# A change to a kernel

A Trainium2 kernel in raw Bass. Each change is traced through the code before it is run; then its result is given, and at the end why.

## The inputs

From the reference program:

~~~python
D_MODEL = 1024
BATCH = 1
SEQ = 256
DEPTH = 1
DEC_BATCH = 8
DEC_SEQ = 8
PAST_LEN = 2048
PAGE_SIZE = 128
HEAD_DIM = 64
MIX_WIDTH = D_MODEL
CONV_CH = MIX_WIDTH // 4
CONV_K = 31
NSA_HEADS = MIX_WIDTH // 2 // HEAD_DIM
NSA_KV_HEADS = max(1, NSA_HEADS // 4)
GQA_GROUP = NSA_HEADS // NSA_KV_HEADS
CMP_BLOCK = 64
SEL_BLOCK = 64
N_SEL = 16
WINDOW = 512
Q_BLOCK = 64
FORCE_SCORE = 1e4
RET_HEADS = MIX_WIDTH // 4 // HEAD_DIM
RET_CHUNK = 128
N_EXPERTS = 32
TOP_K = 4
D_FF = D_MODEL
SWIGLU_LIMIT = 7.0
SWIGLU_ALPHA = 1.702
MOE_BLOCK = 128
PLE_DIM = 256
DEEPNORM_ALPHA = (2 * DEPTH) ** 0.25
DEEPNORM_BETA = (8 * DEPTH) ** -0.25
LN_EPS = 1e-5
NEG_INF = -1e30
TINY = 1e-30
COL_CONV = 2 * CONV_CH
COL_Q = NSA_HEADS * HEAD_DIM
COL_KV = 6 * NSA_KV_HEADS * HEAD_DIM
COL_GATE = 3 * NSA_HEADS
COL_RET = 4 * RET_HEADS * HEAD_DIM
IN_COLS = COL_CONV + COL_Q + COL_KV + COL_GATE + COL_RET
kernel_name = 'hybrid_conv_nsa_retention_moe_decoder_step'
~~~

The reference program's inputs, by name, type and shape:

~~~text
x_prompt: float32 [1, 256, 1024]
x_sample: float32 [8, 8, 1024]
p_prompt: float32 [1, 1, 256, 256]
p_sample: float32 [1, 8, 8, 256]
cache_nsa_kv: float32 [1, 160, 128, 4, 2, 64]
cache_win_kv: float32 [1, 8, 512, 2, 2, 64]
state_ret: float32 [1, 8, 4, 64, 64]
state_conv: float32 [1, 8, 30, 256]
page_table: int32 [8, 16]
w_in: float32 [1, 1024, 2840]
w_out: float32 [1, 1024, 1024]
conv_w: float32 [1, 31, 256]
conv_b: float32 [1, 256]
conv_ln_g: float32 [1, 256]
conv_ln_b: float32 [1, 256]
ret_norm_g: float32 [1, 256]
ln1_g: float32 [1, 1024]
ln1_b: float32 [1, 1024]
w_router: float32 [1, 1024, 32]
b_router: float32 [1, 32]
w_up: float32 [1, 32, 1024, 2048]
b_up: float32 [1, 32, 2048]
w_down: float32 [1, 32, 1024, 1024]
b_down: float32 [1, 32, 1024]
w_ple: float32 [1, 256, 1024]
w_plg: float32 [1, 1024, 1024]
ln2_g: float32 [1, 1024]
ln2_b: float32 [1, 1024]
~~~

## The kernel

This version passes the check below. Parts that the changes do not touch are left out, as marked.

~~~python
import math
F = 4
D, NPR, NB, TS = 1024, 256, 8, 8
NSM = NB * TS
NT = NPR + NSM
KT = D // 128
HD, HEADS, KV, GQ = 64, 8, 2, 4
PAST, PAGE = 2048, 128
NPG = PAST // PAGE
WIN = 512
RH, CC, CK = 4, 256, 31
NE, TOPK, FF, PLE = 32, 4, 1024, 256
CAP = 64
ROUNDS = NT // CAP
ALPHA = 2 ** 0.25
EPS, TINY, NEG = 1e-5, 1e-30, -1e30
LIMIT, SALPHA = 7.0, 1.702
MT = [128, 128, 64]
TQ, TCK, TSK, TWK, TRQ, TRK, TA, TG, TCV, TSV, TWV, TGATE, TRV, TRG = 0, 4, 5, 6, 7, 9, 11, 13, 15, 16, 17, 18, 19, 21
NTILE = 23
def const_layout():
    sizes = dict(ident=128, lower=128, ones=128, headsum=128, iota64=64, iota32=32, kdec=RH, kdec_s=RH,
                 cdec=2, cdec_s=2, bmask=NB, tabwin=WIN, tabsel=WIN, chunkbase=4, tabnew=4 * 128,
                 tabcmp=32, pick=4 * 128, headmask=24, distp=384, distcmp=2 * 4)
    late = dict(dmask=RH * 128, dmask_s=RH * 64, qdec=2 * 128, qmask=2 * NB * 64)
    out, ends = {}, []
    for group in (sizes, late):
        at = 0
        for k, n in group.items():
            out[k] = (at, n)
            at += n
        ends.append(at)
    return out, ends[0], ends[1], set(late)
def constants():
# ... lines 35 to 37 left out
    def put(name, a):
        a = np.asarray(a, np.float64).reshape(a.shape[0], -1)
        o, w = lay[name]
        c = retention if name in late else early
        assert a.shape[1] == w, (name, a.shape, w)
        c[:a.shape[0], o:o + w] = a.astype(np.float32)
# ... lines 44 to 47 left out
    r = p
    b2, g, i, t = r // 64, r // 32 % 2, r // 8 % 4, r % 8
    put("headsum", ((b2[:, None] == b2) & (g[:, None] == g) & (t[:, None] == t)) * 1.0)
    put("iota64", np.tile(np.arange(64.0), (128, 1)))
    put("iota32", np.tile(np.arange(32.0), (128, 1)))
    lg = np.log1p(-np.exp2(-5.0 - np.arange(RH)))
    d = p[None, :] - p[:, None]
    put("dmask", np.stack([np.where(d >= 0, np.exp(lg[h] * np.maximum(d, 0)), 0) for h in range(RH)], 1))
    q = np.arange(64)
    ds = q[None, :] - q[:, None]
# ... lines 58 to 75 left out
    for k in range(4):
        ok = (q[None, :] // 8 == (2 * k + b2)[:, None]) & ((q % 8)[None, :] <= t[:, None])
        new.append(np.tile(np.where(ok, -slope[:, None] * (t[:, None] - (q % 8)[None, :]), NEG), (1, 2)))
# ... lines 79 to 116 left out
def build(nc, A, O):
# ... lines 118 to 121 left out
    ALU, ACT, AX = mybir.AluOpType, mybir.ActivationFunctionType, mybir.AxisListType.X
    MUL, ADD, SUB, MAXOP = ALU.mult, ALU.add, ALU.subtract, ALU.max
    JOB = jobs()
    LAY, NCONST, NLATE, LATE = const_layout()
    TE, VE, SE, GE = nc.tensor, nc.vector, nc.scalar, nc.gpsimd
    ctx = ExitStack()
    with ctx:
        def sem(name):
            return ctx.enter_context(nc.semaphore(name))
        def many(name, n):
            return [sem(f"{name}{k}") for k in range(n)]
        SIZE = 52960
        arena = ctx.enter_context(nc.sbuf_tensor("arena", [128, SIZE], f32))
        page_ids = ctx.enter_context(nc.sbuf_tensor("page_ids", [1, NB * NPG], i32))
        items_i = ctx.enter_context(nc.sbuf_tensor("items_i", [1, 1], i32))
        top_i = ctx.enter_context(nc.sbuf_tensor("top_i", [128, 3, 8], u32))
        conv_w = ctx.enter_context(nc.sbuf_tensor("conv_w", [128, 2, CK + 1], f32))
        psum = ctx.enter_context(nc.psum_tensor("psum", [128, 8, 512], f32))
        def split(a, dims):
            if len(dims) == 1:
                return a
            names = "abcd"[:len(dims)]
            return a.rearrange(f"p ({' '.join(names)}) -> p {' '.join(names)}",
                               **{x: d for x, d in zip(names, dims)})
        class Cut:
            def __init__(self, at, end):
                self.at, self.end = at, end
            def take(self, *dims):
                a = arena[:, self.at:self.at + math.prod(dims)]
                self.at += math.prod(dims)
                assert self.at <= self.end, (dims, self.at, self.end)
                return split(a, dims)
        SLOT = 2048
        U0 = 12 * SLOT
        C0 = U0 + NTILE * NT
# ... lines 157 to 167 left out
        uT = Cut(U0, C0).take(NTILE, NT)
        early_sb = arena[:, C0:C0 + NCONST]
        def const(name, *dims):
            o, n = LAY[name]
            return split((late_sb if name in LATE else early_sb)[:, o:o + n], dims or (n,))
        ident, ones = const("ident"), const("ones")
        rc = Cut(R0, M0)
        kvR = rc.take(3, 6, 128)
        gateR = rc.take(3, 24)
        rvR, rgR, rkR = rc.take(3, 256), rc.take(3, 256), rc.take(3, 256)
# ... lines 178 to 183 left out
        PT = xc.take(22, 128)
# ... lines 185 to 196 left out
        gsig, gs, gtmp = sm.take(3, 24), sm.take(4, 3), split(PT[:, 0, 0:96], (4, 24))
# ... lines 198 to 203 left out
        S, Qbd, Vnew = su.take(2688), su.take(NB, 64), su.take(128)
# ... lines 205 to 207 left out
        retR, convR, sig = ru.take(3, 256), ru.take(3, 256), ru.take(3, 256)
# ... lines 209 to 213 left out
        ec = Cut(X0, SIZE)
        wr, br, pT = ec.take(KT, NE), ec.take(NE), ec.take(2, NT)
        bup = ec.take(NE, 16)
        NI = ROUNDS * NE
        rank_all, gate_all = ec.take(3, NI + 8), ec.take(3, NI + 8)
        Mk, G = ec.take(3, NE), ec.take(3, NE)
        lg, etmp, top8, idxf, g4 = ec.take(NE), ec.take(NE), ec.take(8), ec.take(8), ec.take(8)
        r1 = ec.take(8)
        stats2, mv2, rstd2 = ec.take(2, 6), ec.take(2), ec.take(1)
        P, PG, PGT = ec.take(3, CAP), ec.take(3, 128), ec.take(384)
        xg, hu, y = ec.take(KT, CAP), ec.take(2 * FF), ec.take(D)
        gg, uu, ee, act_sb = ec.take(8, CAP), ec.take(8, CAP), ec.take(8, CAP), ec.take(8, CAP)
        bdn = hu[:, 0:D]
        sg = hu[:, D:2 * D]
        GTs = y[:, 0:NT]
        assert ec.at <= SIZE
        bank_full, bank_free = many("bank_full", 8), many("bank_free", 8)
# ... lines 231 to 233 left out
        sin_in, xrow_in, ln1_in, ln2_in, moe_in = sem("sin_in"), sem("xrow_in"), sem("ln1_in"), sem("ln2_in"), sem("moe_in")
        vnew_in = sem("vnew_in")
        conv_e, conv_ready = sem("conv_e"), sem("conv_ready")
        gate_e, gsig_ready, qbd_ready = sem("gate_e"), sem("gsig_ready"), sem("qbd_ready")
        means_ready, cmp_max, cmp_exp, pcm_ready = sem("means_ready"), sem("cmp_max"), sem("cmp_exp"), sem("pcm_ready")
        pgc_ready = sem("pgc_ready")
        s_max, s_exp, s_fac, s_scaled = sem("s_max"), sem("s_exp"), sem("s_fac"), sem("s_scaled")
# ... lines 241 to 243 left out
        ret_e, ret_done, convn_in, conv_sig, mix_ready = sem("ret_e"), sem("ret_done"), sem("convn_in"), sem("conv_sig"), sem("mix_ready")
# ... lines 245 to 248 left out
        P_ready, PG_ready, gathered, xg_ready = sem("P_ready"), sem("PG_ready"), sem("gathered"), sem("xg_ready")
        up_done, hu_ready, PG_turned, PGT_ready = sem("up_done"), sem("hu_ready"), sem("PG_turned"), sem("PGT_ready")
        hu_turned, g_ready, e_ready, act_ready = sem("hu_turned"), sem("g_ready"), sem("e_ready"), sem("act_ready")
# ... lines 252 to 255 left out
        def bank(job):
            return JOB[job] % 8
        def ps(job):
            return psum[:, bank(job), :]
        def full(eng, job):
            eng.wait_ge(bank_full[bank(job)], JOB[job] // 8 + 1)
        def freed(eng, job):
            eng.wait_ge(bank_free[bank(job)], JOB[job] // 8 + 1)
        def open_bank(pe, job):
            if JOB[job] >= 8:
                pe.wait_ge(bank_free[bank(job)], JOB[job] // 8)
        def steps(eng, s, start=0):
            n = [0]
            def seen(ins):
                n[0] += 1
                ins.then_inc(s, 1)
                eng.wait_ge(s, start + n[0])
            seen.count = n
            return seen
        CONV_STEPS = 2 * 2 * (1 + 2 * (CK - 1))
        NSLOPE = [-(2.0 ** -(hh + 1)) for hh in range(HEADS)]
# ... lines 277 to 281 left out
            def tile_load(j):
                if j >= 4:
                    full(sp, ("proj", j - 4))
                sp.dma_start(w_in[:, j % 4], A["w_in"][j]).then_inc(w_in_here[j % 4], 16)
            def batch_load(b):
                if b >= 3:
                    full(sp, ("o", (b - 3) // 2))
                with sp.Fori(0, NPG) as k:
                    page = sp.value_load(page_ids[0:1, bass.ds(k + b * NPG, 1)], min_val=0, max_val=A["pages"].shape[0] - 1)
                    dst = wslot[:, (b % 3) * 4:(b % 3) * 4 + 4, :].rearrange("p a b -> p (a b)")
                    sp.dma_start(dst[:, bass.ds(k * 512, 512)],
                                 A["pages"][bass.ds(page, 1), :, :].rearrange("a p n -> (a p) n")).then_inc(kv_here[b % 3], 16)
                sp.dma_start(win[:, b % 3], A["windows"][b]).then_inc(kv_here[b % 3], 16)
# ... lines 295 to 326 left out
            def weights(e, c):
                if c < 8:
                    src = up[e, c] if isinstance(e, int) else up[bass.ds(e, 1), c].rearrange("e p n -> (e p) n")
                    return sp.dma_start(wslot[:, c], src).then_inc(w_here[c], 16)
                dst = wslot[:, c].rearrange("p (a n) -> p a n", a=2)
                src = down[e, c - 8] if isinstance(e, int) else down[bass.ds(e, 1), c - 8].rearrange("e p a n -> (e p) a n")
                return sp.dma_start(dst, src).then_inc(w_here[c], 16)
# ... lines 334 to 343 left out
            def item_loads(i, e):
                for c in range(12):
                    if c == 7:
                        sp.wait_ge(up_done, i * 4)
                    else:
                        sp.wait_ge(w_used[c], i)
                    weights(e, c)
# ... lines 351 to 359 left out
        def _(pe):
            def mm(out, lhsT, rhs, start, stop):
                return TE.matmul(out, lhsT, rhs, start=start, stop=stop, skip_group_check=True)
            def turn(out, in_):
                return TE.transpose(out, in_, ident[0:in_.shape[0], 0:in_.shape[0]])
            def close(ins, job):
                ins.then_inc(bank_full[bank(job)], 1)
            def tok(m):
                return slice(m * 128, m * 128 + MT[m])
# ... lines 369 to 379 left out
            for m in range(3):
                for what, tiles in (("rowsA", (TCK, TCV, TSK, TSV)), ("rowsB", (TWK, TWV, TGATE)),
# ... lines 382 to 384 left out
                    for n, t in enumerate(tiles):
                        K = 24 if t == TGATE else 128
                        last = turn(ps(job)[0:MT[m], n * 128:n * 128 + K], uT[0:K, t, tok(m)])
                    close(last, job)
            open_bank(pe, ("gates",))
            pe.wait_ge(gsig_ready, 2)
            for p in range(4):
                last = mm(ps(("gates",))[:, 24 * p:24 * p + 24], const("pick", 4, 128)[0:64, p], gsig[0:64, 2], True, True)
            close(last, ("gates",))
            pe.wait_ge(qbd_ready, 1)
            for p in range(4):
                slot = [(2 * p + b2) % 3 for b2 in range(2)]
# ... lines 397 to 411 left out
                close(mm(ps(job)[:, 0:32], const("headsum"), pcm, True, True), job)
# ... lines 413 to 459 left out
            def prompt_scores(qi, hh):
                i, g = hh % 4, hh // 4
                gp = slice(g * 64, g * 64 + 64)
                Kq = 128 * (qi + 1)
                job = ("ps", qi, hh)
                open_bank(pe, job)
                q = uT[gp, TQ + i, qi * 128:qi * 128 + 128]
                mm(ps(job)[:, 0:Kq], q, uT[gp, TSK, 0:Kq], True, True)
                close(mm(ps(job)[:, 256:256 + Kq], q, uT[gp, TWK, 0:Kq], True, True), job)
# ... lines 469 to 516 left out
            def head(hh):
                return slice((hh % 2) * 64, (hh % 2) * 64 + 64)
            for c in range(3):
                M = MT[c]
# ... lines 521 to 648 left out
            def gather(i1):
                pe.wait_ge(P_ready, i1)
                for k in range(KT):
                    for m in range(3):
                        last = mm(psum[:, 6, k * CAP:(k + 1) * CAP], h[0:MT[m], m, k * 128:k * 128 + 128],
                                  P[0:MT[m], m], m == 0, m == 2)
                last.then_inc(gathered, 1)
            def scatter(i):
                pe.wait_ge(y_ready, i + 1)
                pe.wait_ge(PGT_ready, i + 1)
                for n in range(6):
                    m, c = n // 2, n % 2
                    if n >= 2:
                        pe.wait_ge(added, i * 6 + (n - 1))
                    mm(psum[:, 6 + c, :], PGT[0:CAP, m * 128:m * 128 + 128], y[0:CAP, c * 512:c * 512 + 512], True, True)\
                        .then_inc(scattered, 1)
# ... lines 665 to 668 left out
            with pe.Fori(0, ROUNDS) as r:
                with pe.If(n_items > r * NE):
                    with pe.Fori(0, NE) as e:
# ... lines 672 to 685 left out
                            last = turn(psum[:, 7, tok(m)], PG[0:MT[m], m])
                        last.then_inc(PG_turned, 1)
                        pe.wait_ge(hu_ready, i * 4 + 4)
                        gather(i + 2)
                        for s in range(2):
                            for j in range(8):
                                cols = hu[0:CAP, 2 * j * 128 + s:2 * (j + 1) * 128:2]
                                last = turn(psum[:, 4 + s, j * CAP:(j + 1) * CAP], cols)
                        last.then_inc(hu_turned, 1)
                        pe.wait_ge(act_ready, i + 1)
                        for j in range(8):
                            if j % 2 == 0:
                                pe.wait_ge(w_here[8 + j // 2], i * 16 + 16)
                            for c in range(2):
                                at = (j % 2) * D + c * 512
# ... lines 701 to 705 left out
        def _(act):
            seen = steps(act, act_step)
            def root(n, v):
                act.wait_ge(var_ready, n + 1)
                SE.activation(v, v, ACT.Sqrt).then_inc(std_ready, 1)
            def take(job, *pairs):
                full(act, job)
                for dst, src in pairs:
                    last = SE.activation(dst, src, ACT.Copy)
                last.then_inc(bank_free[bank(job)], 1)
# ... lines 716 to 719 left out
            for j in range(0, NTILE, 2):
                full(act, ("proj", j))
                scale = 0.125 if j in (TQ, TQ + 1, TQ + 2, TQ + 3, TRK, TRK + 1) else 1.0
                SE.activation(uT[:, j], ps(("proj", j))[:, 0:NT], ACT.Copy, scale=scale).then_inc(bank_free[bank(("proj", j))], 1)
            freed(act, ("proj", TG))
            freed(act, ("proj", TG + 1))
            SE.activation(uT[:, TG:TG + 2], uT[:, TG:TG + 2], ACT.Exp, scale=-1.0).then_inc(conv_e, 1)
            for m in range(3):
                M = MT[m]
                b = ps(("rowsB", m))
                take(("rowsB", m), (kvR[0:M, m, 4:6], b[0:M, 0:256].rearrange("p (a b) -> p a b", a=2)),
                     (gateR[0:M, m], b[0:M, 256:280]))
                freed(act, ("rowsB", m))
                SE.activation(gsig[0:M, m], gateR[0:M, m], ACT.Exp, scale=-1.0).then_inc(gate_e, 1)
                take(("rowsD", m), (rkR[0:M, m], ps(("rowsD", m))[0:M, 0:256]))
            freed(act, ("rowsA", 2))
            full(act, ("rowsD", 2))
# ... lines 737 to 758 left out
                def soften(n):
                    for b2 in range(2):
                        act.wait_ge(p_max, 2 * n + b2 + 1)
                        Kq = 128 * (n // 8 + 1)
                        SE.activation(Sp[:, n % 4, b2, 0:Kq], Sp[:, n % 4, b2, 0:Kq], ACT.Exp, bias=nmxp[:, n % 4, b2:b2 + 1],
                                      accum_out=sump[:, n % 4, b2:b2 + 1]).then_inc(p_exp, 1)
                def scale_p(n):
                    act.wait_ge(p_fac, n + 1)
                    Kq = 128 * (n // 8 + 1)
                    seen(SE.activation(Sp[:, n % 4, 0, 0:Kq], Sp[:, n % 4, 0, 0:Kq], ACT.Copy, scale=facp[:, n % 4, 0:1]))
                    SE.activation(Sp[:, n % 4, 1, 0:Kq], Sp[:, n % 4, 1, 0:Kq], ACT.Copy, scale=facp[:, n % 4, 1:2]).then_inc(p_scaled, 1)
# ... lines 770 to 781 left out
                        soften(qi * 8 + 2 * i + 3)
            full(act, ("po", 1, 3))
            freed(act, ("rowsC", 2))
            SE.activation(sig[:, 0:2], rgR[:, 0:2], ACT.Exp, scale=-1.0).then_inc(ret_e, 1)
            SE.activation(sig[0:64, 2], rgR[0:64, 2], ACT.Exp, scale=-1.0).then_inc(ret_e, 1)
            for m in range(3):
                root(m, rstd[0:MT[m]])
            for m in range(3):
                root(3 + m, rstd[0:MT[m], 0:1])
            for m in range(3):
                act.wait_ge(convn_in, m + 1)
                M = MT[m]
                SE.activation(sig[0:M, m], convR[0:M, m], ACT.Exp, scale=-1.0).then_inc(conv_sig, 1)
            for m in range(3):
                root(6 + m, rstd2[0:MT[m]])
            for m in range(3):
                M = MT[m]
                act.wait_ge(top_ready, m + 1)
                SE.activation(g4[0:M, 0:4], top8[0:M, 0:4], ACT.Exp, bias=r1[0:M, 0:1], accum_out=r1[0:M, 1:2]).then_inc(top_exp, 1)
            for m in range(3):
                M = MT[m]
                for c in range(2):
                    job = ("plg", m, c)
                    full(act, job)
                    if m or c:
                        freed(act, ("ple", m, 0) if c else ("ple", m - 1, 1))
                    SE.activation(sg[0:M, 0:512], ps(job)[0:M], ACT.Exp, scale=-1.0).then_inc(bank_free[bank(job)], 1)
            def gathered_copy(i1):
                act.wait_ge(gathered, i1)
                SE.activation(xg, psum[:, 6, :].rearrange("p (k n) -> p k n", k=KT), ACT.Copy).then_inc(xg_ready, 1)
            gathered_copy(1)
            act.wait_ge(items_ready, 1)
            n_items = act.value_load(items_i[0:1, 0:1], min_val=NE, max_val=NI)
            with act.Fori(0, ROUNDS) as r:
                with act.If(n_items > r * NE):
                    with act.Fori(0, NE) as e:
                        i = r * NE + e
                        for n in range(4):
                            act.wait_ge(up_done, i * 4 + (n + 1))
                            SE.activation(hu[0:CAP, n * 512:n * 512 + 512], psum[0:CAP, n, :], ACT.Copy).then_inc(hu_ready, 1)
                        act.wait_ge(PG_turned, i + 1)
                        SE.activation(PGT[0:CAP, 0:NT], psum[0:CAP, 7, 0:NT], ACT.Copy).then_inc(PGT_ready, 1)
                        act.wait_ge(g_ready, i + 1)
                        SE.activation(ee, gg, ACT.Exp, scale=-SALPHA).then_inc(e_ready, 1)
                        gathered_copy(i + 2)
                        act.wait_ge(w_used[11], i + 1)
                        SE.activation(y[0:CAP].rearrange("p (c n) -> p c n", c=2), psum[0:CAP, 4:6, :], ACT.Copy).then_inc(y_ready, 1)
            for m in range(3):
                root(9 + m, rstd2[0:MT[m]])
        @block.vector
        def _(dve):
            seen = steps(dve, dve_step)
            def take(job, *pairs):
                full(dve, job)
                for dst, src in pairs:
                    last = VE.tensor_copy(dst, src)
                last.then_inc(bank_free[bank(job)], 1)
                freed(dve, job)
            def sigmoid_of(e):
                seen(VE.tensor_scalar(e, e, 1.0, None, ADD))
                seen(VE.reciprocal(e, e))
            roots = [0]
            def inverse_root(seen, out, var):
                roots[0] += 1
                VE.tensor_scalar(out, var, EPS, None, ADD).then_inc(var_ready, 1)
                dve.wait_ge(std_ready, roots[0])
                seen(VE.reciprocal(out, out))
            def normed(seen, src, dst, n, width, mvt, stt, rs):
                for k in range(n):
                    w = width // n
                    seen(VE.bn_stats(stt[:, k], src[:, k * w:(k + 1) * w]))
                seen(VE.bn_aggr(mvt, stt[:, 0:n]))
                inverse_root(seen, rs, mvt[:, 1:2])
                seen(VE.tensor_scalar(dst, src, mvt[:, 0:1], rs, SUB, MUL))
# ... lines 856 to 858 left out
            for j in range(1, NTILE, 2):
                full(dve, ("proj", j))
                scale = 0.125 if j in (TQ, TQ + 1, TQ + 2, TQ + 3, TRK, TRK + 1) else 1.0
                VE.tensor_scalar(uT[:, j], ps(("proj", j))[:, 0:NT], scale, None, MUL).then_inc(bank_free[bank(("proj", j))], 1)
            seen(VE.memset(score[:, 0:1], 1e4))
            seen(VE.memset(score[:, 31:33], 1e4))
            dve.wait_ge(conv_e, 1)
            sigmoid_of(uT[:, TG:TG + 2])
            freed(dve, ("proj", TA))
            freed(dve, ("proj", TA + 1))
            dve.wait_ge(conv_in, 48)
# ... lines 870 to 874 left out
            for m in range(3):
                M = MT[m]
                a, c = ps(("rowsA", m)), ps(("rowsC", m))
                take(("rowsA", m), (kvR[0:M, m, 0:4], a[0:M].rearrange("p (a b) -> p a b", a=4)))
                take(("rowsC", m), (rvR[0:M, m], c[0:M, 0:256]), (rgR[0:M, m], c[0:M, 256:512]))
            dve.wait_ge(gate_e, 3)
            seen(VE.tensor_scalar(gsig[:, 0:2], gsig[:, 0:2], 1.0, None, ADD))
            seen(VE.tensor_scalar(gsig[0:64, 2], gsig[0:64, 2], 1.0, None, ADD))
            VE.reciprocal(gsig[:, 0:2], gsig[:, 0:2]).then_inc(gsig_ready, 1)
            VE.reciprocal(gsig[0:64, 2], gsig[0:64, 2]).then_inc(gsig_ready, 1)
            for kind, t in enumerate((TCK, TCV)):
                seen(VE.tensor_reduce(cmp_p[:, kind], uT[:, t, 0:NPR].rearrange("p (n s) -> p n s", s=64), AX, ADD))
            VE.tensor_scalar(cmp_p, cmp_p, 1.0 / 64, None, MUL).then_inc(pmean_ready, 1)
# ... lines 888 to 993 left out
            def prompt_factor(n):
                qi, hh = n // 8, (n % 8) // 2 + 4 * (n % 2)
                dve.wait_ge(p_exp, 2 * n + 2)
                f = facp[:, n % 4]
                seen(VE.tensor_scalar(f, sump[:, n % 4], TINY, None, MAXOP))
                seen(VE.reciprocal(f, f))
                VE.tensor_tensor(f, f, gsig[:, qi, 3 * hh + 1:3 * hh + 3], MUL).then_inc(p_fac, 1)
# ... lines 1001 to 1039 left out
            def heads(a):
                return a.rearrange("p (h e) -> p h e", h=RH)
            def weigh(c, decay):
                M = MT[c]
                for z in range(2):
                    job = ("att", c, z)
                    full(dve, job)
                    VE.tensor_tensor(attT[0:M, z::2, 0:M], ps(job)[0:M].rearrange("p (h e) -> p h e", h=RH)[:, z::2, 0:M],
                                     decay[0:M, z::2], MUL).then_inc(bank_free[bank(job)], 1)
            def take_ro(c):
                M = MT[c]
                for z in range(2):
                    job = ("ro", c, z)
                    take(job, (heads(retR[0:M, c])[:, z::2], heads(ps(job)[0:M, 0:256])[:, z::2]))
# ... lines 1054 to 1056 left out
                VE.tensor_tensor(heads(kd), heads(rkR[:, c]), const("kdec").unsqueeze(2).to_broadcast([128, RH, 64]), MUL)\
# ... lines 1058 to 1072 left out
            VE.tensor_tensor(heads(kd[0:64]), heads(rkR[0:64, 2]), const("kdec_s")[0:64].unsqueeze(2).to_broadcast([64, RH, 64]), MUL)
# ... lines 1074 to 1089 left out
            for hp in range(2):
                job = ("rS_s", hp)
                full(dve, job)
                VE.scalar_tensor_tensor(out=s_in[:, hp], in0=s_in[:, hp], scalar=const("cdec_s")[:, hp:hp + 1],
                                        in1=ps(job).rearrange("p (b e) -> p b e", b=NB), op0=MUL, op1=ADD)\
                    .then_inc(bank_free[bank(job)], 1)
            dve.wait_ge(vec_in, 16)
            dve.wait_ge(ret_e, 2)
            for m in range(3):
                M = MT[m]
                sigmoid_of(sig[0:M, m])
                seen(VE.tensor_tensor(sig[0:M, m], sig[0:M, m], rgR[0:M, m], MUL))
                for hh in range(RH):
                    seen(VE.bn_stats(stats[0:M, hh], retR[0:M, m, hh * 64:hh * 64 + 64]))
# ... lines 1104 to 1116 left out
            for m in range(3):
                M = MT[m]
                take(("cv", m), (convR[0:M, m], ps(("cv", m))[0:M, 0:256]))
                normed(seen, convR[0:M, m], convR[0:M, m], 1, CC, mv[0:M, 0], stats[0:M], rstd[0:M, 0:1])
                seen(VE.tensor_tensor(convR[0:M, m], convR[0:M, m], vecs[0:M, 0], MUL))
                VE.tensor_tensor(convR[0:M, m], convR[0:M, m], vecs[0:M, 1], ADD).then_inc(convn_in, 1)
            for m in range(3):
                M = MT[m]
                dve.wait_ge(conv_sig, m + 1)
                sigmoid_of(sig[0:M, m])
                VE.tensor_tensor(convR[0:M, m], convR[0:M, m], sig[0:M, m], MUL).then_inc(mix_ready, 1)
            for m in range(3):
                M, job = MT[m], ("mx", m)
# ... lines 1130 to 1135 left out
            for m in range(3):
                M = MT[m]
# ... lines 1138 to 1148 left out
            for m in range(3):
                for c in range(2):
                    job = ("hT", m, c)
                    M = MT[m]
                    take(job, (hT[:, 4 * c:4 * c + 4, m * 128:m * 128 + M], ps(job).rearrange("p (k n) -> p k n", k=4)[:, :, 0:M]))
            dve.wait_ge(moe_in, 16 * 5)
            for m in range(3):
# ... lines 1156 to 1161 left out
                seen(VE.tensor_copy(idxf[0:M], top_i[0:M, m, :]))
                VE.tensor_scalar(r1[0:M, 0:1], top8[0:M, 0:1], -1.0, None, MUL).then_inc(top_ready, 1)
                seen(VE.memset(Mk[0:M, m], 0.0))
                seen(VE.memset(G[0:M, m], 0.0))
                for k in range(TOPK):
                    last = VE.scalar_tensor_tensor(out=Mk[0:M, m], in0=const("iota32")[0:M], scalar=idxf[0:M, k:k + 1], in1=Mk[0:M, m],
                                                   op0=ALU.is_equal, op1=ADD)
                    if k < TOPK - 1:
                        seen(last)
                last.then_inc(mask_ready, 1)
                dve.wait_ge(top_exp, m + 1)
                seen(VE.reciprocal(r1[0:M, 2:3], r1[0:M, 1:2]))
                seen(VE.tensor_scalar(g4[0:M, 0:4], g4[0:M, 0:4], r1[0:M, 2:3], None, MUL))
                for k in range(TOPK):
                    seen(VE.tensor_scalar(etmp[0:M], const("iota32")[0:M], idxf[0:M, k:k + 1], g4[0:M, k:k + 1], ALU.is_equal, MUL))
                    seen(VE.tensor_tensor(G[0:M, m], G[0:M, m], etmp[0:M], ADD))
            for m in range(3):
                M = MT[m]
                for c in range(2):
                    cols = slice(c * 512, c * 512 + 512)
                    freed(dve, ("plg", m, c))
                    s = sg[0:M, 0:512]
                    sigmoid_of(s)
                    job = ("ple", m, c)
                    full(dve, job)
                    VE.tensor_tensor(acc[0:M, m, cols], s, ps(job)[0:M], MUL).then_inc(bank_free[bank(job)], 1)
                    freed(dve, job)
                    seen(VE.scalar_tensor_tensor(out=acc[0:M, m, cols], in0=h[0:M, m, cols], scalar=ALPHA,
# ... lines 1190 to 1203 left out
            full(dve, job)
            VE.tensor_reduce(r1[:, 3:4], ps(job)[:, 0:NE], AX, MAXOP).then_inc(bank_free[bank(job)], 1)
            freed(dve, job)
            seen(VE.tensor_scalar(lg[:, 0:ROUNDS], const("iota64")[:, 0:ROUNDS], float(CAP), r1[:, 3:4], MUL, ALU.is_lt))
            seen(VE.tensor_reduce(r1[:, 4:5], lg[:, 0:ROUNDS], AX, ADD))
            seen(VE.tensor_scalar(r1[:, 4:5], r1[:, 4:5], float(NE), None, MUL))
            VE.tensor_copy(items_i[0:1, 0:1], r1[0:1, 4:5]).then_inc(items_ready, 1)
            take(("GT",), (GTs[0:NE], ps(("GT",))[0:NE, 0:NT]))
            for m in range(3):
                M = MT[m]
# ... lines 1214 to 1219 left out
            def choose(seen, out, i, gated):
                for m in range(3):
                    M = MT[m]
                    if gated:
                        last = VE.tensor_scalar(out[0:M, m, 0:CAP], const("iota64")[0:M], rank_all[0:M, m, bass.ds(i, 1)],
                                                gate_all[0:M, m, bass.ds(i, 1)], ALU.is_equal, MUL)
                    else:
                        last = VE.tensor_scalar(out[0:M, m], const("iota64")[0:M], rank_all[0:M, m, bass.ds(i, 1)],
                                                None, ALU.is_equal)
                return last
            seen(VE.memset(PG[:, :, CAP:], 0.0))
            choose(seen, P, 0, False).then_inc(P_ready, 1)
            VE.memset(y[0:CAP], 0.0).then_inc(y_ready, 1)
            VE.memset(PGT[0:CAP], 0.0).then_inc(PGT_ready, 1)
            dve.wait_ge(items_ready, 1)
            n_items = dve.value_load(items_i[0:1, 0:1], min_val=NE, max_val=NI)
            LINKS = 4
            def add_item(i, n):
                m, c = n // 2, n % 2
                dve.wait_ge(scattered, i * 6 + (n + 1))
                a = acc[0:MT[m], m, c * 512:c * 512 + 512]
                VE.tensor_tensor(a, a, psum[0:MT[m], 6 + c, :], ADD).then_inc(added, 1)
            with dve.Fori(0, ROUNDS) as r:
                with dve.If(n_items > r * NE):
                    with dve.Fori(0, NE) as e:
                        i = r * NE + e
                        lseen = steps(dve, dve_loop, i * LINKS)
                        dve.wait_ge(gathered, i + 1)
                        choose(lseen, PG, i, True).then_inc(PG_ready, 1)
                        choose(lseen, P, i + 1, False).then_inc(P_ready, 1)
                        for n in range(6):
                            add_item(i, n)
                        dve.wait_ge(hu_turned, i + 1)
                        b = bup[:, bass.ds(e, 1)].rearrange("p a (s j) -> p (a s) j", s=2)
                        gp_, up_ = (psum[:, 4 + s, :].rearrange("p (j n) -> p j n", j=8) for s in range(2))
                        lseen(VE.tensor_tensor(gg, gp_, b[:, 0].unsqueeze(2).to_broadcast([128, 8, CAP]), ADD))
                        VE.tensor_scalar(gg, gg, LIMIT, None, ALU.min).then_inc(g_ready, 1)
                        lseen(VE.tensor_tensor(uu, up_, b[:, 1].unsqueeze(2).to_broadcast([128, 8, CAP]), ADD))
                        VE.tensor_scalar(uu, uu, LIMIT, -LIMIT, ALU.min, MAXOP)
                        dve.wait_ge(e_ready, i + 1)
                        lseen(VE.tensor_scalar(ee, ee, 1.0, None, ADD))
                        VE.reciprocal(ee, ee)
                        lseen(VE.scalar_tensor_tensor(out=uu, in0=uu, scalar=1.0, in1=gg, op0=ADD, op1=MUL))
                        VE.tensor_tensor(act_sb, uu, ee, MUL).then_inc(act_ready, 1)
                        assert lseen.count[0] == LINKS
            dve.wait_ge(added, n_items * 6)
            for n in range(6):
# ... lines 1267 to 1269 left out
            for m in range(3):
                M = MT[m]
# ... lines 1272 to 1332 left out
    cols = [q[:, :, i].reshape(D, 128) for i in range(4)] + [kv[:, 0], kv[:, 2], kv[:, 4]]
    cols += [at["rq"], at["rk"], at["a"], at["g"], kv[:, 1], kv[:, 3], kv[:, 5], at["gate"], np.zeros((D, 104), w.dtype), at["rv"], at["rg"]]
    cols = np.concatenate(cols, 1)
# ... lines 1336 to 1346 left out
    def ktiles(m):
        return m.reshape(-1, 128, m.shape[1]).transpose(1, 0, 2)
    def spread(v):
        return np.broadcast_to(v, (128,) + v.shape)
# ... lines 1351 to 1365 left out
OUTPUTS = dict(y=(NT, D), nsa_p=(NPR, 4, 128), nsa_s=(NSM, 4, 128), win_p=(NPR, 2, 128), win_s=(NB, WIN, 256),
               ret_p=(128, 2, 64), ret_s=(128, 2, NB, 64), conv_p=(128, 2, CK - 1), conv_s=(128, 2, NB, CK - 1))
def kernel(**inputs):
# ... lines 1369 to 1374 left out
    A = {k: nc.dram_tensor(f"in_{k}", v.shape, mybir.dt.from_np(v.dtype), kind="ExternalInput").ap() for k, v in arrays.items()}
    O = {k: nc.dram_tensor(f"out_{k}", s, mybir.dt.float32, kind="ExternalOutput").ap() for k, s in OUTPUTS.items()}
# ... lines 1377 to 1388 left out
~~~

## The check

Each version is built for the chip and then run in the instruction-level simulator with its race detector on. The run must end, and the outputs must be finite and agree with the reference within bounds. A version can fail by a data race, a semaphore race, a deadlock, NaN or inf, wrong values, a read of memory that it has not written, or a refusal by the build. The simulator fills memory that was never written with NaN and refuses most reads of bytes that still belong to an earlier tile.

## Change 1, to the kernel above

~~~diff
--- before.py
+++ after.py
@@ -10,8 +10,8 @@
 WIN = 512
 RH, CC, CK = 4, 256, 31
 NE, TOPK, FF, PLE = 32, 4, 1024, 256
-CAP = 64
-ROUNDS = NT // CAP
+CAP = 128
+ROUNDS = -(-NT // CAP)
 ALPHA = 2 ** 0.25
 EPS, TINY, NEG = 1e-5, 1e-30, -1e30
 LIMIT, SALPHA = 7.0, 1.702
@@ -19,7 +19,7 @@
 TQ, TCK, TSK, TWK, TRQ, TRK, TA, TG, TCV, TSV, TWV, TGATE, TRV, TRG = 0, 4, 5, 6, 7, 9, 11, 13, 15, 16, 17, 18, 19, 21
 NTILE = 23
 def const_layout():
-    sizes = dict(ident=128, lower=128, ones=128, headsum=128, iota64=64, iota32=32, kdec=RH, kdec_s=RH,
+    sizes = dict(ident=128, lower=128, ones=128, headsum=128, iota=128, kdec=RH, kdec_s=RH,
                  cdec=2, cdec_s=2, bmask=NB, tabwin=WIN, tabsel=WIN, chunkbase=4, tabnew=4 * 128,
                  tabcmp=32, pick=4 * 128, headmask=24, distp=384, distcmp=2 * 4)
     late = dict(dmask=RH * 128, dmask_s=RH * 64, qdec=2 * 128, qmask=2 * NB * 64)
@@ -48,8 +48,7 @@
     r = p
     b2, g, i, t = r // 64, r // 32 % 2, r // 8 % 4, r % 8
     put("headsum", ((b2[:, None] == b2) & (g[:, None] == g) & (t[:, None] == t)) * 1.0)
-    put("iota64", np.tile(np.arange(64.0), (128, 1)))
-    put("iota32", np.tile(np.arange(32.0), (128, 1)))
+    put("iota", np.tile(np.arange(128.0), (128, 1)))
     lg = np.log1p(-np.exp2(-5.0 - np.arange(RH)))
     d = p[None, :] - p[:, None]
     put("dmask", np.stack([np.where(d >= 0, np.exp(lg[h] * np.maximum(d, 0)), 0) for h in range(RH)], 1))
@@ -220,9 +219,10 @@
         lg, etmp, top8, idxf, g4 = ec.take(NE), ec.take(NE), ec.take(8), ec.take(8), ec.take(8)
         r1 = ec.take(8)
         stats2, mv2, rstd2 = ec.take(2, 6), ec.take(2), ec.take(1)
-        P, PG, PGT = ec.take(3, CAP), ec.take(3, 128), ec.take(384)
+        P, PG, PGT = ec.take(3, CAP), ec.take(3, CAP), ec.take(384)
         xg, hu, y = ec.take(KT, CAP), ec.take(2 * FF), ec.take(D)
-        gg, uu, ee, act_sb = ec.take(8, CAP), ec.take(8, CAP), ec.take(8, CAP), ec.take(8, CAP)
+        gg, uu = ec.take(8, CAP), ec.take(8, CAP)
+        act_sb = Cut(U0 + 6 * D, C0).take(8, CAP)
         bdn = hu[:, 0:D]
         sg = hu[:, D:2 * D]
         GTs = y[:, 0:NT]
@@ -234,7 +234,7 @@
         sin_in, xrow_in, ln1_in, ln2_in, moe_in = sem("sin_in"), sem("xrow_in"), sem("ln1_in"), sem("ln2_in"), sem("moe_in")
         vnew_in = sem("vnew_in")
         conv_e, conv_ready = sem("conv_e"), sem("conv_ready")
-        gate_e, gsig_ready, qbd_ready = sem("gate_e"), sem("gsig_ready"), sem("qbd_ready")
+        gsig_ready, qbd_ready = sem("gsig_ready"), sem("qbd_ready")
         means_ready, cmp_max, cmp_exp, pcm_ready = sem("means_ready"), sem("cmp_max"), sem("cmp_exp"), sem("pcm_ready")
         pgc_ready = sem("pgc_ready")
         s_max, s_exp, s_fac, s_scaled = sem("s_max"), sem("s_exp"), sem("s_fac"), sem("s_scaled")
@@ -387,7 +387,7 @@
                         last = turn(ps(job)[0:MT[m], n * 128:n * 128 + K], uT[0:K, t, tok(m)])
                     close(last, job)
             open_bank(pe, ("gates",))
-            pe.wait_ge(gsig_ready, 2)
+            pe.wait_ge(gsig_ready, 3)
             for p in range(4):
                 last = mm(ps(("gates",))[:, 24 * p:24 * p + 24], const("pick", 4, 128)[0:64, p], gsig[0:64, 2], True, True)
             close(last, ("gates",))
@@ -650,7 +650,7 @@
                 pe.wait_ge(P_ready, i1)
                 for k in range(KT):
                     for m in range(3):
-                        last = mm(psum[:, 6, k * CAP:(k + 1) * CAP], h[0:MT[m], m, k * 128:k * 128 + 128],
+                        last = mm(psum[:, 6 + k // 4, (k % 4) * CAP:(k % 4 + 1) * CAP], h[0:MT[m], m, k * 128:k * 128 + 128],
                                   P[0:MT[m], m], m == 0, m == 2)
                 last.then_inc(gathered, 1)
             def scatter(i):
@@ -686,14 +686,16 @@
                             last = turn(psum[:, 7, tok(m)], PG[0:MT[m], m])
                         last.then_inc(PG_turned, 1)
                         pe.wait_ge(hu_ready, i * 4 + 4)
+                        for half_ in range(2):
+                            for s in range(2):
+                                for j in range(4 * half_, 4 * half_ + 4):
+                                    cols = hu[:, 2 * j * 128 + s:2 * (j + 1) * 128:2]
+                                    last = turn(psum[:, 2 * half_ + s, (j % 4) * CAP:(j % 4 + 1) * CAP], cols)
+                            last.then_inc(hu_turned, 1)
                         gather(i + 2)
-                        for s in range(2):
-                            for j in range(8):
-                                cols = hu[0:CAP, 2 * j * 128 + s:2 * (j + 1) * 128:2]
-                                last = turn(psum[:, 4 + s, j * CAP:(j + 1) * CAP], cols)
-                        last.then_inc(hu_turned, 1)
-                        pe.wait_ge(act_ready, i + 1)
                         for j in range(8):
+                            if j % 4 == 0:
+                                pe.wait_ge(act_ready, i * 2 + (j // 4 + 1))
                             if j % 2 == 0:
                                 pe.wait_ge(w_here[8 + j // 2], i * 16 + 16)
                             for c in range(2):
@@ -723,14 +725,14 @@
                 SE.activation(uT[:, j], ps(("proj", j))[:, 0:NT], ACT.Copy, scale=scale).then_inc(bank_free[bank(("proj", j))], 1)
             freed(act, ("proj", TG))
             freed(act, ("proj", TG + 1))
-            SE.activation(uT[:, TG:TG + 2], uT[:, TG:TG + 2], ACT.Exp, scale=-1.0).then_inc(conv_e, 1)
+            SE.activation(uT[:, TG:TG + 2], uT[:, TG:TG + 2], ACT.Sigmoid).then_inc(conv_e, 1)
             for m in range(3):
                 M = MT[m]
                 b = ps(("rowsB", m))
                 take(("rowsB", m), (kvR[0:M, m, 4:6], b[0:M, 0:256].rearrange("p (a b) -> p a b", a=2)),
                      (gateR[0:M, m], b[0:M, 256:280]))
                 freed(act, ("rowsB", m))
-                SE.activation(gsig[0:M, m], gateR[0:M, m], ACT.Exp, scale=-1.0).then_inc(gate_e, 1)
+                SE.activation(gsig[0:M, m], gateR[0:M, m], ACT.Sigmoid).then_inc(gsig_ready, 1)
                 take(("rowsD", m), (rkR[0:M, m], ps(("rowsD", m))[0:M, 0:256]))
             freed(act, ("rowsA", 2))
             full(act, ("rowsD", 2))
@@ -782,8 +784,8 @@
                         soften(qi * 8 + 2 * i + 3)
             full(act, ("po", 1, 3))
             freed(act, ("rowsC", 2))
-            SE.activation(sig[:, 0:2], rgR[:, 0:2], ACT.Exp, scale=-1.0).then_inc(ret_e, 1)
-            SE.activation(sig[0:64, 2], rgR[0:64, 2], ACT.Exp, scale=-1.0).then_inc(ret_e, 1)
+            SE.activation(sig[:, 0:2], rgR[:, 0:2], ACT.Sigmoid).then_inc(ret_e, 1)
+            SE.activation(sig[0:64, 2], rgR[0:64, 2], ACT.Sigmoid).then_inc(ret_e, 1)
             for m in range(3):
                 root(m, rstd[0:MT[m]])
             for m in range(3):
@@ -791,7 +793,7 @@
             for m in range(3):
                 act.wait_ge(convn_in, m + 1)
                 M = MT[m]
-                SE.activation(sig[0:M, m], convR[0:M, m], ACT.Exp, scale=-1.0).then_inc(conv_sig, 1)
+                SE.activation(sig[0:M, m], convR[0:M, m], ACT.Sigmoid).then_inc(conv_sig, 1)
             for m in range(3):
                 root(6 + m, rstd2[0:MT[m]])
             for m in range(3):
@@ -805,10 +807,10 @@
                     full(act, job)
                     if m or c:
                         freed(act, ("ple", m, 0) if c else ("ple", m - 1, 1))
-                    SE.activation(sg[0:M, 0:512], ps(job)[0:M], ACT.Exp, scale=-1.0).then_inc(bank_free[bank(job)], 1)
+                    SE.activation(sg[0:M, 0:512], ps(job)[0:M], ACT.Sigmoid).then_inc(bank_free[bank(job)], 1)
             def gathered_copy(i1):
                 act.wait_ge(gathered, i1)
-                SE.activation(xg, psum[:, 6, :].rearrange("p (k n) -> p k n", k=KT), ACT.Copy).then_inc(xg_ready, 1)
+                SE.activation(xg.rearrange("p (a k) n -> p a (k n)", a=2), psum[:, 6:8, :], ACT.Copy).then_inc(xg_ready, 1)
             gathered_copy(1)
             act.wait_ge(items_ready, 1)
             n_items = act.value_load(items_i[0:1, 0:1], min_val=NE, max_val=NI)
@@ -821,8 +823,10 @@
                             SE.activation(hu[0:CAP, n * 512:n * 512 + 512], psum[0:CAP, n, :], ACT.Copy).then_inc(hu_ready, 1)
                         act.wait_ge(PG_turned, i + 1)
                         SE.activation(PGT[0:CAP, 0:NT], psum[0:CAP, 7, 0:NT], ACT.Copy).then_inc(PGT_ready, 1)
-                        act.wait_ge(g_ready, i + 1)
-                        SE.activation(ee, gg, ACT.Exp, scale=-SALPHA).then_inc(e_ready, 1)
+                        for half_ in range(2):
+                            act.wait_ge(g_ready, i * 2 + (half_ + 1))
+                            js = slice(4 * half_, 4 * half_ + 4)
+                            SE.activation(act_sb[:, js], gg[:, js], ACT.Sigmoid, scale=SALPHA).then_inc(e_ready, 1)
                         gathered_copy(i + 2)
                         act.wait_ge(w_used[11], i + 1)
                         SE.activation(y[0:CAP].rearrange("p (c n) -> p c n", c=2), psum[0:CAP, 4:6, :], ACT.Copy).then_inc(y_ready, 1)
@@ -837,9 +841,6 @@
                     last = VE.tensor_copy(dst, src)
                 last.then_inc(bank_free[bank(job)], 1)
                 freed(dve, job)
-            def sigmoid_of(e):
-                seen(VE.tensor_scalar(e, e, 1.0, None, ADD))
-                seen(VE.reciprocal(e, e))
             roots = [0]
             def inverse_root(seen, out, var):
                 roots[0] += 1
@@ -863,7 +864,6 @@
             seen(VE.memset(score[:, 0:1], 1e4))
             seen(VE.memset(score[:, 31:33], 1e4))
             dve.wait_ge(conv_e, 1)
-            sigmoid_of(uT[:, TG:TG + 2])
             freed(dve, ("proj", TA))
             freed(dve, ("proj", TA + 1))
             dve.wait_ge(conv_in, 48)
@@ -877,11 +877,6 @@
                 a, c = ps(("rowsA", m)), ps(("rowsC", m))
                 take(("rowsA", m), (kvR[0:M, m, 0:4], a[0:M].rearrange("p (a b) -> p a b", a=4)))
                 take(("rowsC", m), (rvR[0:M, m], c[0:M, 0:256]), (rgR[0:M, m], c[0:M, 256:512]))
-            dve.wait_ge(gate_e, 3)
-            seen(VE.tensor_scalar(gsig[:, 0:2], gsig[:, 0:2], 1.0, None, ADD))
-            seen(VE.tensor_scalar(gsig[0:64, 2], gsig[0:64, 2], 1.0, None, ADD))
-            VE.reciprocal(gsig[:, 0:2], gsig[:, 0:2]).then_inc(gsig_ready, 1)
-            VE.reciprocal(gsig[0:64, 2], gsig[0:64, 2]).then_inc(gsig_ready, 1)
             for kind, t in enumerate((TCK, TCV)):
                 seen(VE.tensor_reduce(cmp_p[:, kind], uT[:, t, 0:NPR].rearrange("p (n s) -> p n s", s=64), AX, ADD))
             VE.tensor_scalar(cmp_p, cmp_p, 1.0 / 64, None, MUL).then_inc(pmean_ready, 1)
@@ -1097,7 +1092,6 @@
             dve.wait_ge(ret_e, 2)
             for m in range(3):
                 M = MT[m]
-                sigmoid_of(sig[0:M, m])
                 seen(VE.tensor_tensor(sig[0:M, m], sig[0:M, m], rgR[0:M, m], MUL))
                 for hh in range(RH):
                     seen(VE.bn_stats(stats[0:M, hh], retR[0:M, m, hh * 64:hh * 64 + 64]))
@@ -1123,7 +1117,6 @@
             for m in range(3):
                 M = MT[m]
                 dve.wait_ge(conv_sig, m + 1)
-                sigmoid_of(sig[0:M, m])
                 VE.tensor_tensor(convR[0:M, m], convR[0:M, m], sig[0:M, m], MUL).then_inc(mix_ready, 1)
             for m in range(3):
                 M, job = MT[m], ("mx", m)
@@ -1164,7 +1157,7 @@
                 seen(VE.memset(Mk[0:M, m], 0.0))
                 seen(VE.memset(G[0:M, m], 0.0))
                 for k in range(TOPK):
-                    last = VE.scalar_tensor_tensor(out=Mk[0:M, m], in0=const("iota32")[0:M], scalar=idxf[0:M, k:k + 1], in1=Mk[0:M, m],
+                    last = VE.scalar_tensor_tensor(out=Mk[0:M, m], in0=const("iota")[0:M, 0:NE], scalar=idxf[0:M, k:k + 1], in1=Mk[0:M, m],
                                                    op0=ALU.is_equal, op1=ADD)
                     if k < TOPK - 1:
                         seen(last)
@@ -1173,7 +1166,7 @@
                 seen(VE.reciprocal(r1[0:M, 2:3], r1[0:M, 1:2]))
                 seen(VE.tensor_scalar(g4[0:M, 0:4], g4[0:M, 0:4], r1[0:M, 2:3], None, MUL))
                 for k in range(TOPK):
-                    seen(VE.tensor_scalar(etmp[0:M], const("iota32")[0:M], idxf[0:M, k:k + 1], g4[0:M, k:k + 1], ALU.is_equal, MUL))
+                    seen(VE.tensor_scalar(etmp[0:M], const("iota")[0:M, 0:NE], idxf[0:M, k:k + 1], g4[0:M, k:k + 1], ALU.is_equal, MUL))
                     seen(VE.tensor_tensor(G[0:M, m], G[0:M, m], etmp[0:M], ADD))
             for m in range(3):
                 M = MT[m]
@@ -1181,7 +1174,6 @@
                     cols = slice(c * 512, c * 512 + 512)
                     freed(dve, ("plg", m, c))
                     s = sg[0:M, 0:512]
-                    sigmoid_of(s)
                     job = ("ple", m, c)
                     full(dve, job)
                     VE.tensor_tensor(acc[0:M, m, cols], s, ps(job)[0:M], MUL).then_inc(bank_free[bank(job)], 1)
@@ -1204,7 +1196,7 @@
             full(dve, job)
             VE.tensor_reduce(r1[:, 3:4], ps(job)[:, 0:NE], AX, MAXOP).then_inc(bank_free[bank(job)], 1)
             freed(dve, job)
-            seen(VE.tensor_scalar(lg[:, 0:ROUNDS], const("iota64")[:, 0:ROUNDS], float(CAP), r1[:, 3:4], MUL, ALU.is_lt))
+            seen(VE.tensor_scalar(lg[:, 0:ROUNDS], const("iota")[:, 0:ROUNDS], float(CAP), r1[:, 3:4], MUL, ALU.is_lt))
             seen(VE.tensor_reduce(r1[:, 4:5], lg[:, 0:ROUNDS], AX, ADD))
             seen(VE.tensor_scalar(r1[:, 4:5], r1[:, 4:5], float(NE), None, MUL))
             VE.tensor_copy(items_i[0:1, 0:1], r1[0:1, 4:5]).then_inc(items_ready, 1)
@@ -1221,19 +1213,18 @@
                 for m in range(3):
                     M = MT[m]
                     if gated:
-                        last = VE.tensor_scalar(out[0:M, m, 0:CAP], const("iota64")[0:M], rank_all[0:M, m, bass.ds(i, 1)],
+                        last = VE.tensor_scalar(out[0:M, m, 0:CAP], const("iota")[0:M], rank_all[0:M, m, bass.ds(i, 1)],
                                                 gate_all[0:M, m, bass.ds(i, 1)], ALU.is_equal, MUL)
                     else:
-                        last = VE.tensor_scalar(out[0:M, m], const("iota64")[0:M], rank_all[0:M, m, bass.ds(i, 1)],
+                        last = VE.tensor_scalar(out[0:M, m], const("iota")[0:M], rank_all[0:M, m, bass.ds(i, 1)],
                                                 None, ALU.is_equal)
                 return last
-            seen(VE.memset(PG[:, :, CAP:], 0.0))
             choose(seen, P, 0, False).then_inc(P_ready, 1)
             VE.memset(y[0:CAP], 0.0).then_inc(y_ready, 1)
             VE.memset(PGT[0:CAP], 0.0).then_inc(PGT_ready, 1)
             dve.wait_ge(items_ready, 1)
             n_items = dve.value_load(items_i[0:1, 0:1], min_val=NE, max_val=NI)
-            LINKS = 4
+            LINKS = 8
             def add_item(i, n):
                 m, c = n // 2, n % 2
                 dve.wait_ge(scattered, i * 6 + (n + 1))
@@ -1249,18 +1240,19 @@
                         choose(lseen, P, i + 1, False).then_inc(P_ready, 1)
                         for n in range(6):
                             add_item(i, n)
-                        dve.wait_ge(hu_turned, i + 1)
-                        b = bup[:, bass.ds(e, 1)].rearrange("p a (s j) -> p (a s) j", s=2)
-                        gp_, up_ = (psum[:, 4 + s, :].rearrange("p (j n) -> p j n", j=8) for s in range(2))
-                        lseen(VE.tensor_tensor(gg, gp_, b[:, 0].unsqueeze(2).to_broadcast([128, 8, CAP]), ADD))
-                        VE.tensor_scalar(gg, gg, LIMIT, None, ALU.min).then_inc(g_ready, 1)
-                        lseen(VE.tensor_tensor(uu, up_, b[:, 1].unsqueeze(2).to_broadcast([128, 8, CAP]), ADD))
-                        VE.tensor_scalar(uu, uu, LIMIT, -LIMIT, ALU.min, MAXOP)
-                        dve.wait_ge(e_ready, i + 1)
-                        lseen(VE.tensor_scalar(ee, ee, 1.0, None, ADD))
-                        VE.reciprocal(ee, ee)
-                        lseen(VE.scalar_tensor_tensor(out=uu, in0=uu, scalar=1.0, in1=gg, op0=ADD, op1=MUL))
-                        VE.tensor_tensor(act_sb, uu, ee, MUL).then_inc(act_ready, 1)
+                        bias = bup[:, bass.ds(e, 1)].rearrange("p a (s j) -> p (a s) j", s=2)
+                        for half_ in range(2):
+                            js = slice(4 * half_, 4 * half_ + 4)
+                            g_t, u_t = (psum[:, 2 * half_ + s, :].rearrange("p (j n) -> p j n", j=4) for s in range(2))
+                            gate, up_, sg_ = gg[:, js], uu[:, js], act_sb[:, js]
+                            dve.wait_ge(hu_turned, i * 2 + (half_ + 1))
+                            lseen(VE.tensor_tensor(gate, g_t, bias[:, 0, js].unsqueeze(2).to_broadcast([128, 4, CAP]), ADD))
+                            VE.tensor_scalar(gate, gate, LIMIT, None, ALU.min).then_inc(g_ready, 1)
+                            lseen(VE.tensor_tensor(up_, u_t, bias[:, 1, js].unsqueeze(2).to_broadcast([128, 4, CAP]), ADD))
+                            lseen(VE.tensor_scalar(up_, up_, LIMIT, -LIMIT, ALU.min, MAXOP))
+                            lseen(VE.scalar_tensor_tensor(out=up_, in0=up_, scalar=1.0, in1=gate, op0=ADD, op1=MUL))
+                            dve.wait_ge(e_ready, i * 2 + (half_ + 1))
+                            VE.tensor_tensor(sg_, up_, sg_, MUL).then_inc(act_ready, 1)
                         assert lseen.count[0] == LINKS
             dve.wait_ge(added, n_items * 6)
             for n in range(6):
~~~

### Trace

1. The hunks, in order.
- CAP 64→128, ROUNDS = ceil(320/128) = 3, so NI = 96.
- `iota64` and `iota32` become one `iota` of 128 columns; NCONST grows by 32.
- PG is (3, CAP). xg, gg, uu double. `ee` goes. `act_sb` moves to `Cut(U0 + 6 * D, C0)`.
- Semaphore `gate_e` goes. PE waits `gsig_ready` 3.
- `gather` writes banks 6 and 7.
- The hu transposes go to banks 0–3 in two halves, before `gather(i + 2)`. `hu_turned`, `act_ready`, `g_ready`, `e_ready` count two per item.
- ACT: Exp→Sigmoid for uT[TG], gsig, sig, sg, act_sb. `gsig_ready` is now raised by ACT. `gathered_copy` reads banks 6:8.
- DVE: `sigmoid_of` and the gsig block go, the iota reads are renamed, the PG memset goes, LINKS = 8, the SwiGLU runs in halves.

2. Space. The ec region changes per partition, in fp32 words: xg +512; P +192; PG 0; gg, uu, ee, act_sb 2048 → gg, uu 2048; rank_all and gate_all 2·3·168 → 2·3·104, −384. Net +320 words. X0 is left out, so no total can be formed. `act_sb` starts at U0+6144 and ends at U0+7168, under C0 = U0+23·320 = U0+7360, so the `Cut` assert holds. What else lies there in the expert phase is left out. The new name is first written by the Sigmoid, behind `g_ready`, and read behind `e_ready`.

3. gsig. The removed block took with it `dve.wait_ge(gate_e, 3)`. ACT writes `gsig[0:M, m]` for m = 0, 1, 2 and raises `gsig_ready` to 1, 2, 3; PE's wait for 3 covers its read of `gsig[0:64, 2]`. Does DVE's `prompt_factor` read `gsig[:, qi, ...]` unordered? It first waits `p_exp` at 2n+2, raised by Exp instructions that stand later on ACT's queue than the Sigmoids. The Trainium skill, page "PSUM — Partial Sum Buffer", states that ScalarE's queue is strict FIFO. DVE reads between lines 888 and 993 are left out.

4. Other Sigmoids. `conv_e`, `ret_e` (wait 2) and `conv_sig` (wait m+1) keep their waits, and the values equal the old 1/(1+exp(−x)). For `sg`, `freed(dve, ("plg", m, c))` is raised by the Sigmoid itself. The conv loop loses its `seen` links, but the MUL reads convR, whose write was confirmed through `convn_in` then `conv_sig`. Closed.

5. Banks 0–3 for the transposes. ACT reads `psum[0:CAP, n, :]` for n = 0..3, raising `hu_ready`; PE waits `hu_ready` i·4+4 (4, 8, …, 384 at i = 95) before the first `turn`. DVE reads banks 0, 1 after `hu_turned` 2i+1 while PE writes banks 2, 3: disjoint. The next item's up matmuls into banks 0–3 follow PE's waits on `act_ready` 2i+1 and 2i+2, which come after DVE's reads. Column range (j%4)·128 ends at 512, one bank. This part holds.

6. DVE chain. Four `lseen` per half, eight per item, matching LINKS. The `min` on `gate` has no `lseen`, but two waited instructions stand between it and the `scalar_tensor_tensor` that reads it, as in step with `g_ready`. ACT's write of `act_sb[:, js]` for item i+1 waits `g_ready`, which follows `hu_turned`, raised by PE after item i's down matmuls in queue order. The bias slices `bias[:, 0, js]` give 4 values for 4 groups.

7. Bank 7, the new access. Before the change `gather` wrote only bank 6. Now k = 4..7 write `psum[:, 7, 0:512]`. PE order in item i: `turn(psum[:, 7, tok(m)], PG[0:MT[m], m])`, increment `PG_turned`; `pe.wait_ge(hu_ready, i * 4 + 4)`; 16 transposes; `gather(i + 2)`. ACT order in item i: four hu copies; wait `PG_turned` i+1; `SE.activation(PGT[0:CAP, 0:NT], psum[0:CAP, 7, 0:NT], ACT.Copy).then_inc(PGT_ready, 1)`. Does any PE wait place that read of bank 7 before the gather's write?
- `hu_ready` i·4+4 comes from the copy before the PGT copy, so it says nothing of it.
- `gather` waits only `P_ready` i+2. DVE raises that from `choose(lseen, P, i + 1, False)` after `gathered` i+1; it has no link to ACT's PGT copy of item i.
- `PGT_ready` is waited for only in `scatter(i)`, at i+1. The prologue memset makes the value 1, so the copy of item i makes it i+2, which `scatter(i+1)` waits for: after `gather(i+2)`.
- The lines between the `PG_turned` increment and `gather(i + 2)` are all printed, and none holds another wait. A wait on `PGT_ready` i+2 earlier than `PG_turned` would deadlock, so the left-out lines 672–685 cannot supply it.

Item 0: `PG_turned` 1, `hu_ready` 4, `P_ready` 2; PE may write bank 7 with `PGT_ready` still at 1. The same holds for i = 16 and for the last item. The read and the write cover the same bytes, columns 0:320 on all 128 partitions. The PSUM page also states that two engines on one bank and quadrant at once collide. The 16 transposes and 12 bank-6 matmuls in between probably give ACT time, but they order nothing. This is an unordered read and write of PSUM on the first trip.

8. Bank 7 again, the other side. ACT's `gathered_copy` now reads bank 7, which `scatter` (c = 1) and the PG transposes of the next item overwrite. The wait on `xg_ready` lies in lines 672–685, left out, so this is not decided. DVE's `add_item(i, 5)` reads bank 7; the wait on `added` before the PG transposes is also left out.

9. Removed memset. PG is now 128 wide and `choose` fills `out[0:M, m, 0:CAP]`; the transpose reads only `PG[0:MT[m], m]`. All read bytes are written. `iota[0:M]` is 128 wide against the 128-wide output. `rank_all` reads at i+1 ≤ 96, under NI+8. The filling of `rank_all` by round is left out.

10. Weighing. The build could refuse on the ec assert after +320 words, but that cannot be formed from the printed lines. The gsig reads in left-out DVE lines are open and would be a race too. The fault shown by the printed lines is step 7: `gather(i + 2)` writes bank 7 with nothing ordering it after ACT's copy into PGT, on every schedule, from item 0. The forecast is a data race on PSUM bank 7.

Verdict before the run: it fails with a data race (chance of passing: 7 in 100).

### Result

The version failed with a data race.

~~~text
PsumBankConflict: PSUM bank conflict (core 0): PE WRITE(psum) and the earlier Activation READ(psum) both use PSUM bank 7, partitions 0-31, and nothing orders them: the earlier instruction is Activation instruction #167 and engine PE is only synchronized with Activation instructions through #166.
Prior Instruction I-2745 : ACT Activation wait:S[PG_turned]>=R[Activation_tmp_2742] out=[dt.float32@arena_set+45471:[[52960, 128], [1, 320]]] in=[dt.float32@psum_set+3584:[[4096, 128], [1, 320]], 0, 1, 0] func=ActivationFunctionType.Copy  update:S[PGT_ready]++1
Current Instruction I-2297 :  PE Matmult out=[dt.float32@psum_set+3584:[[4096, 128], [1, 128]]] in=[dt.float32@arena_set+44703:[[52960, 128], [1, 128]], dt.float32@arena_set+28160:[[52960, 128], [1, 128]]] start_tensor_calc=True stop_tensor_calc=False tile_size=(128, 128) tile_position=(0, 0) 
~~~

## Trying a fix

Step 7 found this. Activation instruction #167 is I-2745, the PGT copy reading columns 0:320 of bank 7; I-2297 is the k = 4, m = 0 matmul of gather(i + 2), at column 0. PE's wait on hu_ready reaches only #166. PE must wait for PGT_ready i + 2.

~~~diff
--- before.py
+++ after.py
@@ -693,4 +693,5 @@
                                     last = turn(psum[:, 2 * half_ + s, (j % 4) * CAP:(j % 4 + 1) * CAP], cols)
                             last.then_inc(hu_turned, 1)
+                        pe.wait_ge(PGT_ready, i + 2)
                         gather(i + 2)
                         for j in range(8):
~~~

The prologue memset makes PGT_ready 1 and the copy of item i makes it i + 2. That copy needs only PG_turned i + 1 and earlier work, so the new wait closes no cycle. The next increment follows the next PG_turned, after this wait. The left-out waits on xg_ready and added likely already guard bank 7. A fault hidden in the halved SwiGLU chain or in the reused act_sb space is the main remaining risk. Chance of passing: 87 in 100.

The patched version passed the check.

The run confirms that the wait on `PGT_ready` closes the reported pair and that the +320 words and the new semaphore counts pass; the patched version was not run on a chip. The patch cures the fault. Placed before the whole gather, it also holds k = 0..3, which write only bank 6, so their overlap with the PGT copy is given up. A wait ahead of k = 4 would do. The forecast's waits on `xg_ready` and `added` were guessed at left-out lines.

## Why change 1 failed

Two engines on one PSUM bank and quadrant need semaphore order: the check's message demands it, and the Trainium skill, page "PSUM — Partial Sum Buffer", gives the same rule. Before the change `gather` wrote only bank 6, and `scatter`, which does write the copied bank, waited on `PGT_ready`.

A chip is exposed whenever ACT runs late: that page reports status 1004 and wrong reads for an overlap, and a still later copy would read gathered data (not run).

The trace in hindsight. Step 7 decided it, and it holds: it named the pair and showed which copy PE's last wait covers.

Steps 2, 3, 8 and 9 left points open on left-out lines. The patched version differs from the failing one by one wait, so the +320 words fit, and the detector reports nothing on the gsig reads, on `gathered_copy` against later bank-7 writes, or on `rank_all`; its silence speaks for the simulator run alone. Step 7's "probably give ACT time" was a guess, not run. The message does not name the item; item 0 is likely. No second fault showed.

To carry over. When a wider tile makes a matmul spill into another PSUM bank, list the other engines' reads and writes of that bank and find, for each, a PE wait ahead of the first new write that cannot pass until that access has finished, be it on the access's own increment or on one ordered after it; a wait on the instruction before the access does not cover it.
